# A change to a kernel

A Trainium2 kernel in Tile. Each change is traced through the code before it is run; then its result is given, and at the end why.

## The inputs

From the reference program:

~~~python
D_MODEL = 1024
BATCH = 1
SEQ = 1024
DEPTH = 1
GRID_W = 64
EPS = 1e-6
ATTN_HEADS = 8
ATTN_KV_HEADS = 2
ATTN_HEAD_DIM = 64
ATTN_WIDTH = ATTN_HEADS * ATTN_HEAD_DIM
KV_WIDTH = ATTN_KV_HEADS * ATTN_HEAD_DIM
Q_BLOCK = 128
ROPE_THETA = 10000.0
MLSTM_HEADS = 4
MLSTM_HEAD_DIM = 128
MLSTM_WIDTH = MLSTM_HEADS * MLSTM_HEAD_DIM
MLSTM_CHUNK = 64
CONV_WIDTH = 5
N_GATES = 4 * MLSTM_HEADS
FORGET_BIAS_LO = 3.0
FORGET_BIAS_HI = 6.0
MIX_WIDTH = ATTN_WIDTH + MLSTM_WIDTH
IN_PROJ_WIDTH = ATTN_WIDTH + 2 * KV_WIDTH + 4 * MLSTM_WIDTH + N_GATES
FFN_HIDDEN = 256 * ((8 * D_MODEL + 3 * 256 - 1) // (3 * 256))
HEAD_DIM = 64
MIX_WIDTH_2 = D_MODEL
FOX_HEADS = (MIX_WIDTH_2 // 2) // HEAD_DIM
SWA_Q_HEADS = (MIX_WIDTH_2 // 2) // HEAD_DIM
SWA_KV_HEADS = 2
SWA_GROUP = SWA_Q_HEADS // SWA_KV_HEADS
WINDOW = 128
RMS_EPS = 1e-6
FOX_W = FOX_HEADS * HEAD_DIM
SWA_W = SWA_Q_HEADS * HEAD_DIM
SWA_KV_W = SWA_KV_HEADS * HEAD_DIM
_drawn_inputs = setup_inputs
def setup_inputs(seed=0):
    out = dict(first_inputs(seed))
    for name, value in second_inputs(seed + 1).items():
        if name != "x":
            out[name + "_2"] = value
    return out
def setup_inputs(seed=0):
    import zlib
    import numpy as np
    out = dict(_drawn_inputs(seed))
    spreads = {}
    factors = {'norm_mix_g': 8.0,
     'q_norm_g': 8.0,
     'k_norm_g': 8.0,
     'conv_b': 200.0,
     'mlstm_norm_g': 33.208,
     'norm_ffn_g': 3.961,
     'final_norm_g': 8.108,
     'sinks_2': 64.0,
     'b_ada_2': 5.733,
     'g_pre_2': 3.399,
     'g_post_2': 13.622}
    for name, (base, spread) in spreads.items():
        noise = np.random.default_rng([zlib.crc32(name.encode()), seed]).standard_normal(out[name].shape)
        drawn = base * np.exp(spread * noise) if base else spread * noise
        out[name] = jnp.asarray(drawn.astype(out[name].dtype))
    for name, factor in factors.items():
        out[name] = (out[name] * factor).astype(out[name].dtype)
    return out
~~~

## The kernel

This version passes the check below. Parts that the changes do not touch are left out, as marked.

~~~python
import math
from contextlib import ExitStack
import numpy as np
import concourse.bass as bass
import concourse.tile as tile
from concourse import mybir
F32 = mybir.dt.float32
F32R = mybir.dt.float32r
BF16 = mybir.dt.bfloat16
I32 = mybir.dt.int32
AF = mybir.ActivationFunctionType
ALU = mybir.AluOpType
AX = mybir.AxisListType
PSUM = bass.MemoryType.PSUM
DRAM = bass.MemoryType.DRAM
P = 128
D = 1024
S = 1024
NT = S // P
NK = D // P
# ... lines 21 to 27 left out
class Kernel:
    def __init__(self, tc, ins, out):
        self.tc, self.nc, self.i, self.out = tc, tc.nc, ins, out
    def dbg(self, name, ap):
        if name in DIAG:
            self.nc.sync.dma_start(DIAG[name], ap)
    def pool(self, name, bufs=1, space=None, side=None):
        kw = {"name": name, "bufs": bufs}
        if space is not None:
            kw["space"] = space
        else:
            kw["side"] = side or "right"
            kw["reuse_waits"] = "tile"
        return self.tc.tile_pool(**kw)
    def raw(self):
        return self.wp.tile([P, 1056], F32, name="wr", tag="wr", bufs=2)
    def page(self, src, n, g=None, wide=False):
        nc = self.nc
        raw = self.raw()
        nc.sync.dma_start(raw[:, :n], src)
        if g is not None:
            nc.gpsimd.tensor_tensor(raw[:, :n], raw[:, :n], g[:, :n], op=ALU.mult)
        if wide:
            hi, lo = (self.w2.tile([P, 1056], F32R, name=x, tag=x, bufs=4) for x in ("vh", "vl"))
        else:
            hi, lo = (self.wp.tile([P, 1024], F32R, name=x, tag=x, bufs=2) for x in ("wh", "wl"))
        nc.scalar.activation(hi[:, :n], raw[:, :n], AF.Copy)
        nc.vector.tensor_sub(lo[:, :n], raw[:, :n], hi[:, :n].bitcast(F32))
        return hi, lo
    def split(self, hi, lo, src, scale=1.0):
        nc = self.nc
        nc.scalar.activation(hi, src, AF.Copy, scale=scale)
        if scale == 1.0:
            nc.vector.tensor_sub(lo, src, hi.bitcast(F32))
        else:
            nc.vector.scalar_tensor_tensor(lo, src, scale, hi.bitcast(F32), op0=ALU.mult, op1=ALU.subtract)
    def mm3(self, ps, l, r, first, last):
        mm = self.nc.tensor.matmul
# ... lines 66 to 77 stand in the diff
        nc.gpsimd.tensor_scalar(t, ss, scale, EPS, op0=ALU.mult, op1=ALU.add)
        nc.gpsimd.tensor_tensor(t, t, self.mhalf[:, 0:1].to_broadcast([P, n]), op=ALU.pow)
        return t
    def run(self):
        nc, tc = self.nc, self.tc
        with ExitStack() as st:
            e = st.enter_context
            self.cp = e(self.pool("const", side="left"))
            self.wp = e(self.pool("w", side="left"))
# ... lines 87 to 93 stand in the diff
            self.block2()
    def constants(self):
        nc, cp = self.nc, self.cp
# ... lines 97 to 123 left out
    def cond(self, name):
# ... lines 125 to 129 left out
    def mod_half(self, pool, cond, src, c0, wa=4):
# ... lines 131 to 140 left out
    def mod_col(self, pool, cond, src, j, bias, wa=4):
# ... lines 142 to 150 left out
    def mod_row(self, pool, cond, src, j, bias_src, wa=4):
        nc = self.nc
        d = self.dp.tile([1, D], F32, name=f"drow{j}_{src.tensor.name}")
        for h in range(2):
            c = slice(j * D + h * 512, j * D + (h + 1) * 512)
            acc = self.mod_half(pool, cond, src, c.start, wa)
            ps = self.psB()
            nc.tensor.matmul(ps[0:1, :], self.ones[:, 0:1], acc, start=True, stop=True)
            b = pool.tile([1, 512], F32, name="mb", tag="mb", bufs=1)
            nc.sync.dma_start(b, bias_src[0:1, c])
            nc.vector.tensor_add(b, ps[0:1, :], b)
            nc.sync.dma_start(d[:, h * 512:(h + 1) * 512], b)
        return d
# ... lines 164 to 169 left out
    def h_tiles(self, ks=range(NK), halves=range(2)):
        mk = lambda n: self.hp.tile([P, 512], F32R, name=n, tag="h", bufs=self.hbufs)
        return {(x, k): (mk(f"hh{x}{k}"), mk(f"hl{x}{k}")) for x in halves for k in ks}
    def sumsq(self, pool, x, scale=1.0):
        nc = self.nc
        junk = pool.tile([P, D], F32, name="junk", tag="junk", bufs=1)
        ss = pool.tile([P, 1], F32, name="ss", tag="ss", bufs=2)
        nc.scalar.activation(junk, x, AF.Square, accum_out=ss)
# ... lines 178 to 189 left out
    def proj_tok(self, hT, groups, t):
        c = slice(t % 4 * P, (t % 4 + 1) * P)
        for k in range(NK):
# ... lines 193 to 197 left out
            for ps, r in groups:
                mm(ps, l[1], r[k][0], start=False, stop=(k == NK - 1))
    def proj_T(self, hT, page, half, ps, width=P):
        for k in range(NK):
            s = slice(k * width, (k + 1) * width)
            self.mm3(ps, (page[0][:, s], page[1][:, s]), hT[half, k], k == 0, k == NK - 1)
    def pages_tok(self, src, per, width, wide=True):
        r = []
        for p in range(src.shape[0]):
            hi, lo = self.page(src[p], per * width, wide=wide)
            for q in range(per):
                s = slice(q * width, (q + 1) * width)
                r.append((hi[:, s], lo[:, s]))
        return r
    def block1(self):
        nc, i, dp = self.nc, self.i, self.dp
# ... lines 214 to 222 stand in the diff
            def norm(t):
                x = xs[t]
# ... lines 225 to 227 left out
                nc.vector.tensor_scalar(x, x, r[:, 0:1], None, op0=ALU.mult)
            sc1 = self.mod_col(p0, cond, i["w_ada"], 1, bada, 12)
            for t in range(4):
                norm(t)
            sh1 = self.mod_col(p0, cond, i["w_ada"], 0, bada, 12)
            G1 = self.gcol("norm_mix_g", sc1)
            self.to_hT(p0, xs[:4], 0, G1, sh1, hT)
            for t in range(4, 8):
# ... lines 236 to 265 stand in the diff
        v_d = self.dp.tile([4, P, NT, P], F32, name="v_d")
        gb = p.tile([P, NT, 16], F32, name="gb")
        gbias = p.tile([P, 16], F32, name="gbias")
        nc.sync.dma_start(gbias, i["gate_b"].to_broadcast([P, 16]))
        w = self.pages_tok(i["w_vg"], 2, 528)
        for t in range(NT):
            v = p.tile([P, 512], F32, name="ev", tag="ev", bufs=2)
            for half in range(2):
                ps = self.psC()
                c = slice(half * 264, (half + 1) * 264)
                self.proj_tok(hT, [(ps[:, :264], [(x[:, c], y[:, c]) for x, y in w])], t)
                m = 264 if half == 0 else 248
                nc.scalar.activation(v[:, c.start:c.start + m], ps[:, :m], AF.Copy)
# ... lines 279 to 285 stand in the diff
        ng = p.tile([P, 512], F32, name="ng")
        nc.sync.dma_start(ng, i["mlstm_norm_g"].to_broadcast([P, 512]))
        nc.vector.tensor_scalar(ng, ng, 0.5, None, op0=ALU.mult)
        w = self.pages_tok(i["w_o"], 2, 512)
        for t in range(NT):
            a = self.psC()
            self.proj_tok(hT, [(a, w)], t)
            og = p.tile([P, 512], F32, name="ev", tag="ev", bufs=2)
            nc.scalar.activation(og, a, AF.Tanh, scale=0.5)
# ... lines 295 to 322 stand in the diff
        a, z, z2 = t("lsa"), t("lsz"), t("lsq")
        nc.scalar.activation(a, x, AF.Abs)
        nc.scalar.activation(a, a, AF.Exp, scale=-1.0)
        nc.vector.tensor_scalar(z, a, 2.0, None, op0=ALU.add)
# ... lines 327 to 330 left out
        for j in range(15, 0, -2):
            nc.vector.tensor_mul(out, out, z2)
            nc.vector.tensor_scalar(out, out, 1.0 / j, None, op0=ALU.add)
        nc.vector.scalar_tensor_tensor(out, out, 2.0, z, op0=ALU.mult, op1=ALU.mult)
# ... lines 335 to 338 left out
    def mem_gates(self, p, gb):
        nc = self.nc
        t64 = lambda n: p.tile([P, 64], F32, name=n)
        gv = gb.rearrange("p c (d f h) -> p d c f h", d=2, f=2)
# ... lines 343 to 347 left out
        ps = self.psB()
# ... lines 349 to 357 left out
        for d in range(2):
# ... lines 359 to 374 left out
            for n, c in enumerate(order):
# ... lines 376 to 379 left out
                nc.vector.tensor_tensor_scan(r, zero[:, 0:1].to_broadcast([4, P]), r, mc[:, c:c + 1], op0=ALU.add, op1=ALU.max)
# ... lines 381 to 383 left out
            M = X[:, 0:S]
# ... lines 385 to 390 left out
        nc.scalar.activation(fl, fl, AF.Exp, scale=-1.0)
        mm = p.tile([P, 2, 4, 16], F32, name="mm")
        for d in range(2):
            for h in range(4):
                nc.sync.dma_start(mm[:, d, h, :], md[d][h:h + 1, S:S + 16].to_broadcast([P, 16]))
# ... lines 396 to 401 left out
                                 mm[:, d, :, 8:16].rearrange("p h c -> p c h"))
        nc.scalar.activation(ws, ws, AF.Exp)
# ... lines 404 to 415 stand in the diff
        st = T("st")
        for half in range(2):
            ps = self.psB()
            for c in range(4):
# ... lines 420 to 431 stand in the diff
            nc.scalar.activation(W, W, AF.Exp)
            nc.vector.tensor_mul(W, W, st)
            qw = Mb
            nc.gpsimd.tensor_tensor(qw, g["mm"][:, d, h, 0:8].unsqueeze(2).to_broadcast([P, NT, P]), Mb, op=ALU.subtract)
            nc.scalar.activation(qw, qw, AF.Exp)
            nc.vector.scalar_tensor_tensor(qw, q3, KS, qw, op0=ALU.mult, op1=ALU.mult)
            kw = T("kw")
            for half in range(2):
                ps = self.psB()
                for c in range(4):
                    nc.tensor.transpose(ps[:, c * P:(c + 1) * P], k3[:, half * 4 + c, :], self.ident)
                nc.vector.tensor_tensor(kw[:, half * 4:half * 4 + 4, :], ps.rearrange("p (c t) -> p c t", t=P),
                                        col("ws")[:, half * 4:half * 4 + 4].unsqueeze(2).to_broadcast([P, 4, P]), op=ALU.mult)
            order = list(range(NT)) if d == 0 else list(range(NT - 1, -1, -1))
            C = p.tile([P, NT, 129], F32, name="C", tag="C", bufs=1)
            for n in range(0, NT - 1, 3):
                ps = self.psB()
                cs = order[n:min(n + 3, NT - 1)]
                for x, c in enumerate(cs):
                    nc.tensor.matmul(ps[:, x * 129:(x + 1) * 129], kw[:, c, :], v1[:, c, :], start=True, stop=True)
                for x, c in enumerate(cs):
                    nx = order[n + x + 1]
                    if n + x == 0:
                        nc.vector.tensor_copy(C[:, nx, :], ps[:, 0:129])
                    else:
                        nc.vector.scalar_tensor_tensor(C[:, nx, :], C[:, c, :], g["dec"][:, d, h, c:c + 1],
                                                       ps[:, x * 129:(x + 1) * 129], op0=ALU.mult, op1=ALU.add)
            for n in range(0, NT, 3):
                cs = order[n:min(n + 3, NT)]
                ps = self.psB()
                for x, c in enumerate(cs):
                    o = ps[:, x * 129:(x + 1) * 129]
                    first = c == order[0]
                    nc.tensor.matmul(o, W[:, c, :], v1[:, c, :], start=True, stop=first)
                    if not first:
                        nc.tensor.matmul(o, qw[:, c, :], C[:, c, :], start=False, stop=True)
# ... lines 468 to 477 left out
                for x, c in enumerate(cs):
                    if d == 0:
                        nc.scalar.activation(hsum[:, c, :], psv[:, x, :P], AF.Copy, scale=den[:, x:x + 1])
                    else:
# ... lines 482 to 498 stand in the diff
                nc.tensor.transpose(ps[:, c * P:(c + 1) * P], hsum[:, half * 4 + c, :], self.ident)
            s = slice(half * 512, (half + 1) * 512)
            self.split(yh[:, s], yl[:, s], ps)
        ym = self.dp.tile([2, P, S], F32, name=f"ym_d{h}")
        nc.sync.dma_start(ym[0], yh.bitcast(F32))
        nc.sync.dma_start(ym[1], yl.bitcast(F32))
        self.dbg(f"ymem{h}", yh.bitcast(F32))
        return ym
    def rope_tile(self, p, ps, n, tab, r, half):
# ... lines 508 to 510 left out
        if r is not None:
            xn = p.tile([P, 512], F32, name="xn", bufs=2)
            nc.vector.tensor_tensor(v3(xn), v3(ps), r.unsqueeze(2).to_broadcast([P, n, 64]), op=ALU.mult)
        else:
            xn = p.tile([P, 512], F32, name="xn", bufs=2)
            nc.scalar.activation(xn[:, :w], ps[:, :w], AF.Copy)
        y = p.tile([P, 512], F32, name="yr", bufs=2)
        nc.vector.tensor_tensor(v3(y), v3(xn), tab[:, 0:1, :].to_broadcast([P, n, 64]), op=ALU.mult)
# ... lines 519 to 526 left out
    def q_stack(self, p, y, q_d, t, scale=1.0):
        nc = self.nc
        s = p.tile([P, 8, 2, 64], F32R, name="stk", bufs=2)
        self.split(s[:, :, 0, :], s[:, :, 1, :], y, scale)
        flat = s.rearrange("p h x d -> p (h x d)")
        for half in range(2):
            pt = self.psB()
            for c in range(4):
                hh = half * 4 + c
                nc.tensor.transpose(pt[:, c * P:(c + 1) * P].bitcast(F32R), flat[:, hh * P:(hh + 1) * P], self.identr)
            o = p.tile([P, 4, P], F32, name="qo", bufs=3)
            nc.scalar.activation(o, pt.rearrange("p (h t) -> p h t", t=P), AF.Copy)
            nc.sync.dma_start(q_d[half * 4:half * 4 + 4, :, t * P:(t + 1) * P].rearrange("h p t -> p h t"), o)
    def k_stack(self, p, y, k_d, t):
        nc = self.nc
        s = p.tile([P, 2, 2, 2, 64], F32R, name="stk2", bufs=2)
        self.split(s[:, :, 0, 0, :], s[:, :, 1, 0, :], y)
        nc.gpsimd.tensor_scalar(s[:, :, :, 1, :], s[:, :, :, 0, :].bitcast(F32), 1.0, 1.0, op0=ALU.mult, op1=ALU.mult)
        flat = s.rearrange("p j x y d -> p (j x y d)")
        pt = self.psB()
        for c in range(4):
            nc.tensor.transpose(pt[:, c * P:(c + 1) * P].bitcast(F32R), flat[:, c * P:(c + 1) * P], self.identr)
# ... lines 549 to 559 stand in the diff
                nc.sync.dma_start(t[:, 0, :], i[n].to_broadcast([P, 64]))
                t4 = t.rearrange("p x (a b c) -> p x a b c", b=2, c=16)
                nc.vector.tensor_copy(t4[:, 1], t4[:, 0, :, ::-1, :])
            nc.vector.tensor_scalar(gq, gq, QS, None, op0=ALU.mult)
            for which in range(2):
                w = self.pages_tok(i["w_q"], 2, 512) if which == 0 else self.pages_tok(i["w_kv"], 4, 256, False)
# ... lines 566 to 572 stand in the diff
                    ss = p.tile([P, 8], F32, name="ss8", bufs=2)
                    nc.vector.tensor_reduce(ss[:, :nh], sq[:, :n].rearrange("p (h d) -> p h d", d=64), axis=AX.X, op=ALU.add)
                    r = self.rstd(p, ss[:, :nh], nh, 1.0 / 64, f"a{which}")
                    tab = p.tile([P, 2, 64], F32, name="tab", bufs=2)
                    nc.sync.dma_start(tab, i["rope1"][t])
                    nc.gpsimd.tensor_tensor(tab, tab, gk if which else gq, op=ALU.mult)
                    y = self.rope_tile(p, ps, nh, tab, r, 16)
                    if which == 0:
# ... lines 581 to 597 stand in the diff
                    pt = self.pt_tiles(p, NT)
                    for u in range(2):
                        c = slice((qp * 2 + u) * P, (qp * 2 + u + 1) * P)
                        s = self.psA()
                        for half in range(2):
                            w = slice(half * 512, (half + 1) * 512)
                            nc.tensor.matmul(s[:, w], q[x][:, c], k[0][:, w], start=True, stop=False)
                            nc.tensor.matmul(s[:, w], q[x][:, c], k[1][:, w], start=False, stop=True)
                        nm = p.tile([P, 1], F32, name="nm", tag="nm", bufs=4)
                        nc.vector.tensor_reduce(nm, s, axis=AX.X, op=ALU.max, negate=True)
# ... lines 608 to 620 stand in the diff
        nc.sync.dma_start(pi_, i["positions_2"])
        pos = p.tile([P, NT], F32, name="pos")
# ... lines 623 to 627 left out
        nc.vector.tensor_tensor(ang, pos.unsqueeze(2).to_broadcast([P, NT, 32]), fr.unsqueeze(1).to_broadcast([P, NT, 32]), op=ALU.mult)
# ... lines 629 to 631 left out
        for q in range(4):
            u = 2.0 ** (math.floor(math.log2(rest)) - 6)
            parts.append(math.floor(rest / u) * u)
            rest -= parts[-1]
        parts.append(rest)
        big = 12582912.0
        for w in range(2):
            nc.vector.tensor_scalar(kk, ang, 1 / two_pi, 0.0 if w == 0 else 0.25, op0=ALU.mult, op1=ALU.add)
            nc.vector.tensor_scalar(kk, kk, big, big, op0=ALU.add, op1=ALU.subtract)
            for n, c in enumerate(parts):
                nc.vector.scalar_tensor_tensor(r, kk, -c, ang if n == 0 else r, op0=ALU.mult, op1=ALU.add)
            if w == 1:
                nc.vector.tensor_scalar(r, r, math.pi / 2, None, op0=ALU.add)
            nc.vector.tensor_scalar(r, r, 3.1415925, -3.1415925, op0=ALU.min, op1=ALU.max)
            if w == 0:
                nc.scalar.activation(tab[:, :, 1, 32:], r, AF.Sin)
                nc.vector.tensor_scalar(tab[:, :, 1, 0:32], tab[:, :, 1, 32:], -1.0, None, op0=ALU.mult)
# ... lines 649 to 651 left out
        self.rope2_d = self.dp.tile([NT, P, P], F32, name="rope2_d")
        nc.sync.dma_start(self.rope2_d.rearrange("t p n -> p t n"), tab.rearrange("p t x d -> p t (x d)"))
        self.dbg("rope2", tab)
    def load_r(self, p, ds, tag, bufs=2):
        r = []
        for x, d in enumerate(ds):
            t = p.tile([P, S], F32R, name=f"{tag}{x}", tag=tag, bufs=bufs)
            self.nc.gpsimd.dma_start(t, d.bitcast(F32R))
# ... lines 660 to 670 stand in the diff
        nc.gpsimd.tensor_scalar(pr[:, :w], pr[:, :w], sm[:, 0:1], 1.0, op0=ALU.mult, op1=ALU.mult)
        for k0 in range(0, n, 4):
            m = min(4, n - k0)
            ps = self.psB()
            for c in range(m):
                nc.tensor.transpose(ps[:, c * P:(c + 1) * P], pr[:, (k0 + c) * P:(k0 + c + 1) * P], self.ident)
            d = [x[k0 // 4][:, :m, u * P:(u + 1) * P] for x in pt]
            self.split(d[0], d[1], ps[:, :m * P].rearrange("p (c t) -> p c t", t=P))
    def pv(self, pt, n0, n1, V):
        nc = self.nc
        o = self.psB()
        for kt in range(n1):
            c = slice(0 if kt < n0 else P, 256)
            for x in range(2):
                nc.tensor.matmul(o[:, c], V(kt), pt[x][kt // 4][:, kt % 4, c], start=(kt == 0 and x == 0), stop=(kt == n1 - 1 and x == 1))
        return o
    def join(self, p, O):
        nc = self.nc
        f = p.tile([P, 256], F32, name="of", tag="of", bufs=2)
        nc.scalar.activation(f[0:64, :], O[0][64:128, :256], AF.Copy)
        nc.vector.tensor_add(f[0:64, :], O[0][0:64, :256], f[0:64, :])
        nc.scalar.activation(f[64:128, :], O[1][0:64, :256], AF.Copy)
        nc.vector.tensor_add(f[64:128, :], O[1][64:128, :256], f[64:128, :])
        return f
# ... lines 695 to 698 left out
    def out_groups(self, yT, src, post):
        mm = self.nc.tensor.matmul
        n = 0
        for ch in range(2):
            w = self.pages_tok(src[ch], 2, 512)
            for half in range(2):
                if n % 2 == 0:
# ... lines 706 to 712 stand in the diff
                        l = [x[:, t * P:(t + 1) * P] for x in yT[half, k]]
# ... lines 714 to 728 stand in the diff
        hT = {}
        with self.pool("o1") as p:
            g1 = self.row(p, g1_d, "g1")
            for t in range(NT):
                nc.sync.dma_start(self.x2[t], i["x"][t * P:(t + 1) * P, :])
            xh = []
            sc2 = self.mod_col(p, cond, i["w_ada"], 4, bada)
            sh2 = self.mod_col(p, cond, i["w_ada"], 3, bada)
            G2 = self.gcol("norm_ffn_g", sc2)
            def post(t, ch, ps):
                c = slice(ch * 512, (ch + 1) * 512)
                m = p.tile([P, 512], F32, name="mix", bufs=2)
                nc.vector.tensor_mul(m, ps, g1[:, c])
                x = self.x2[t]
                nc.vector.tensor_add(x[:, c], x[:, c], m)
                if ch == 1:
                    self.dbg(f"x2_{t}", x)
                    ss = self.sumsq(p, x)
                    r = self.rstd(p, ss, 1, 1.0 / D, "n")
                    n = p.tile([P, D], F32, name="xh", bufs=4)
                    nc.vector.tensor_scalar(n, x, r[:, 0:1], None, op0=ALU.mult)
                    xh.append(n)
                    if t % 4 == 3:
                        hT.update(self.h_tiles(halves=[t // 4]))
                        self.to_hT(p, xh[-4:], t // 4, G2, sh2, hT)
            self.out_groups(yT, i["w_out"], post)
        return hT
# ... lines 756 to 812 left out
    def block2(self):
        nc, i, dp = self.nc, self.i, self.dp
        x_d = dp.tile([NT, P, D], F32, name="x_d")
        self.left.close()
        V = self.left.enter_context(self.pool("v2", side="left")).tile([P, NT, 2, P], F32R, name="V2")
        hst = ExitStack()
        self.hp, self.hbufs = hst.enter_context(self.pool("h3", side="left")), 32
        hT = {}
        with self.pool("n2") as p:
# ... lines 822 to 824 left out
            for t in range(NT):
                x = self.x2[t]
                r = self.rstd(p, self.sumsq(p, x), 1, 1.0 / D, "n")
                nc.vector.scalar_tensor_tensor(x, x, r[:, 0:1], fg, op0=ALU.mult, op1=ALU.mult)
                nc.sync.dma_start(x_d[t], x)
                self.dbg(f"x4_{t}", x)
                r = self.rstd(p, self.sumsq(p, x), 1, 1.0 / D, "n")
                n = p.tile([P, D], F32, name="xh", bufs=4)
                nc.vector.tensor_scalar(n, x, r[:, 0:1], None, op0=ALU.mult)
                xh.append(n)
                if t % 4 == 3:
# ... lines 836 to 841 stand in the diff
        self.right.close()
        qf_d = dp.tile([8, P, S], F32, name="qf_d")
# ... lines 844 to 849 stand in the diff
            with self.pool("fox") as p:
                nb = p.tile([P, P], BF16, name="nband")
                nc.vector.tensor_scalar(nb, self.band[:, P:], -1.0, None, op0=ALU.mult)
                for hp in range(4):
                    self.proj_qkf(bg, hT, hp, qf_d, kf_d)
                    self.fox_pair(p, hp, nb, qf_d, kf_d, vf_d, c_d, of_d[hp])
                for c in range(8):
                    self.proj_z(bg, hT, c, z_d[c])
            hst.close()
            self.hp, self.hbufs = self.left.enter_context(self.pool("h4", side="left")), 32
            yT = {}
            with self.pool("swa") as p:
                self.swa(p, V, qs_d, ks_d, z_d, yT)
                for c in range(4):
                    o = p.tile([P, S], F32, name="go", bufs=2)
                    z = p.tile([P, S], F32, name="gz", bufs=2)
                    nc.sync.dma_start(o, of_d[c])
                    nc.sync.dma_start(z, z_d[c])
                    y = self.h_tiles(ks=[c])
                    yT.update(y)
                    nc.gpsimd.tensor_tensor(o, o, z, op=ALU.mult)
# ... lines 871 to 876 stand in the diff
        nc, i = self.nc, self.i
        vf_d = self.dp.tile([8, P, NT, P], F32, name="vf_d")
        c_d = self.dp.tile([8, S], F32, name="c_d")
# ... lines 880 to 883 left out
        for t in range(NT):
            ab = self.psA()
# ... lines 886 to 889 left out
            for x, ps in enumerate((a, b)):
                self.split(vs[:, 4 * x:4 * x + 4, 0:64], vs[:, 4 * x:4 * x + 4, 64:],
# ... lines 892 to 896 left out
        rows = p.tile([8, S], F32, name="frow")
        for half in range(2):
            ps = self.psB()
# ... lines 900 to 902 left out
            nc.scalar.activation(rows[:, half * 512:(half + 1) * 512], ps[0:8, :], AF.Copy)
        nc.vector.tensor_tensor_scan(rows, self.ones[0:8, 0:1].to_broadcast([8, S]), rows, 0.0, op0=ALU.mult, op1=ALU.add)
        nc.sync.dma_start(c_d, rows)
        self.dbg("cum", rows)
        return vf_d, c_d
    def qkv2(self, p, hT, V):
        nc, i = self.nc, self.i
        qs_d = self.dp.tile([8, P, S], F32, name="qs_d")
        ks_d = self.dp.tile([4, P, S], F32, name="ks_d")
        self.rope2_tables(p)
        for which in (1, 0):
# ... lines 914 to 920 stand in the diff
                y = self.rope_tile(p, ps, nh, tab, None, 32)
                if which == 0:
                    self.q_stack(p, y, qs_d, t, QS)
                else:
                    self.k_stack(p, y, ks_d, t)
                    self.split(V[:, t, :, 0:64], V[:, t, :, 64:128], ps[:, 128:256].rearrange("p (j d) -> p j d", d=64), 0.5)
        return qs_d, ks_d
    def proj_qkf(self, p, hT, hp, qf_d, kf_d):
        nc = self.nc
        for m in range(2):
            page = self.page(self.i["w_zqk"][8 + 2 * hp + m], 1024)
            for half in range(2):
                ps = self.psC()
                self.proj_T(hT, page, half, ps)
                cs = slice(half * 512, (half + 1) * 512)
                hi = p.tile([P, 512], F32R, name="shi", bufs=2)
                lo = p.tile([P, 512], F32R, name="slo", bufs=2)
                self.split(hi, lo, ps, -QS if m == 0 else 1.0)
                hf, lf = hi.bitcast(F32), lo.bitcast(F32)
                for x in range(2):
                    h = 2 * hp + x
                    r = slice(x * 64, (x + 1) * 64)
# ... lines 943 to 949 left out
    def proj_z(self, p, hT, c, dst):
        nc = self.nc
        page = self.page(self.i["w_zqk"][c], 1024)
        for half in range(2):
# ... lines 954 to 959 left out
    def fox_pair(self, p, hp, nb, qf_d, kf_d, vf_d, c_d, of_d):
# ... lines 961 to 972 left out
        for qp in range(4):
            O = []
            for x in range(2):
                pt = self.pt_tiles(p, 2 * qp + 2)
                for u in range(2):
# ... lines 978 to 982 left out
                    for k0 in range(0, w, 512):
                        ks = slice(k0, min(k0 + 512, w))
# ... lines 985 to 990 left out
                    nc.vector.tensor_tensor_reduce(out=sp[:, :w], in0=s[:, :w], in1=cb[x][:, :w], op0=ALU.add, op1=ALU.min,
                                                   scale=1.0, scalar=1e30, accum_out=nm)
# ... lines 993 to 1012 left out
    def swa_block(self, p, b, j, q, k, V, z, y, sk, nsk):
# ... lines 1014 to 1018 left out
        ks = slice((b - 1 + first) * P, (b + 1) * P)
# ... lines 1020 to 1029 left out
        pr = p.tile([P, 4, 256], F32, name="pr4", bufs=3)
# ... lines 1031 to 1039 left out
        for kt in range(n):
# ... lines 1041 to 1043 left out
            pt = [p.tile([P, 512], F32R, name=f"ps{a}", tag="pts", bufs=6) for a in range(2)]
# ... lines 1045 to 1081 left out
def arrays_of(v):
    A = np.ascontiguousarray
# ... lines 1084 to 1101 left out
    qk = chunks(w[:, 768:1792])
# ... lines 1103 to 1105 left out
    cw = np.concatenate([f["conv_w"][0], f["conv_b"]], 0).reshape(6, 8, P)
# ... lines 1107 to 1113 left out
    qa, ka, va, fa, za, qb, kb, vb, zb = (w[:, s[n]:s[n + 1]] for n in range(9))
    r["w_vf"] = tok(np.concatenate([va, fa], 1), 2)
# ... lines 1116 to 1118 left out
    r["w_zqk"] = A(np.concatenate([chunks(za), chunks(zb), np.stack([q, k], 1).reshape(8, P, D)], 0))
    r["positions_2"] = A(f["positions_2"].reshape(NT, P).T)
    t = np.arange(S)
    fr = (np.float32(10000.0) ** (-np.arange(0, 32, 2, dtype=np.float32) / np.float32(32))).astype(np.float32)
    tab = np.zeros((S, 2, 2, 2, 16), np.float32)
# ... lines 1124 to 1127 left out
    r["rope1"] = A(tab.reshape(NT, P, 2, 64))
    r["freq2"] = (np.float32(10000.0) ** (-np.arange(32, dtype=np.float32) / np.float32(32))).astype(np.float32).reshape(1, 32)
    return r
def kernel(**inputs):
    import concourse.bacc as _bacc
    import concourse.tile as _tile
    from concourse.bass_utils import run_bass_kernel_spmd as _run
    nc = _bacc.Bacc("TRN2", target_bir_lowering=False, num_devices=1)
    arrays, aps = {}, {}
    for name, a in arrays_of(inputs).items():
        arrays[f"in_{name}_dram"] = a
        aps[name] = nc.dram_tensor(f"in_{name}_dram", a.shape, mybir.dt.from_np(a.dtype), kind="ExternalInput").ap()
    out = nc.dram_tensor("out_0_dram", (S, D), F32, kind="ExternalOutput").ap()
    with _tile.TileContext(nc) as tc:
        Kernel(tc, aps, out).run()
    r = _run(nc, [arrays], core_ids=[0])
    return r.results[0]["out_0_dram"].reshape(1, S, D)
~~~

## The check

Each version is built for the chip and then run in the instruction-level simulator with its race detector on. The run must end, and the outputs must be finite and agree with the reference within bounds. A version can fail by a data race, a semaphore race, a deadlock, NaN or inf, wrong values, a read of memory that it has not written, or a refusal by the build. The simulator fills memory that was never written with NaN and refuses most reads of bytes that still belong to an earlier tile. Tile gives a tile its slot at its first write; tiles of one tag take their slots in the order in which the code first writes them, while other ready work may be reordered; a deadlock over slots is found when the kernel is built. The race detector takes semaphore waits and drains, with what follows from them, as order. Queue order serves between TensorE's matmuls and transposes, except in the row-tile case below; on another engine it does not order a compute instruction's write after an earlier compute instruction's read, whatever the distance. It also counts as data races, when nothing orders them, two engines on one PSUM bank and 32-partition quadrant, reads included; two matmuls from different row tiles of one tiling mode into one bank and quadrant; and two Pool instructions in which different Q7 cores both read or both write the same 16 partitions, the cores being counted from each operand's start partition. A wait on an engine's compute instruction covers its earlier compute instructions. Most reads of SBUF or PSUM bytes last written under another tensor's name are refused, padding included.

## Change 1, to the kernel above

~~~diff
--- before.py
+++ after.py
@@ -66,12 +66,18 @@
         mm(ps, l[0], r[0], start=first, stop=False)
         mm(ps, l[0], r[1], start=False, stop=False)
         mm(ps, l[1], r[0], start=False, stop=last)
+    def banks(self, **n):
+        self.pst.close()
+        self.pn = n
+        self.pp = self.pst.enter_context(self.tc.tile_pool(name="ps_" + "".join(n), bufs=1, space=PSUM, reuse_waits="tile"))
+    def ps(self, tag):
+        return self.pp.tile([P, 1024 if tag == "A" else 512], F32, name="ps" + tag, tag=tag, bufs=self.pn[tag])
     def psA(self):
-        return self.pp.tile([P, 1024], F32, name="psA", tag="A", bufs=2)
+        return self.ps("A")
     def psB(self):
-        return self.pp.tile([P, 512], F32, name="psB", tag="B", bufs=3)
+        return self.ps("B")
     def psC(self):
-        return self.pp.tile([P, 512], F32, name="psC", tag="C", bufs=1)
+        return self.ps("C")
     def rstd(self, pool, ss, n, scale, tag):
         nc = self.nc
         t = pool.tile([P, n], F32, name=f"rs_{tag}", tag=f"rs_{tag}", bufs=2)
@@ -87,7 +93,8 @@
             self.left = e(ExitStack())
             self.right = e(ExitStack())
             self.w2 = self.right.enter_context(self.pool("w2"))
-            self.pp = e(self.pool("ps", space=PSUM))
+            self.pst = e(ExitStack())
+            self.banks(B=4, C=4)
             self.dp = e(self.pool("dram", space=DRAM))
             self.constants()
             self.block1()
@@ -214,9 +221,7 @@
         cond = self.cond("c")
         bada = self.cp.tile([P, 48], F32, name="bada")
         nc.sync.dma_start(bada, i["b_ada_c"])
-        V = self.left.enter_context(self.pool("v1", side="left")).tile([P, NT, 2, P], F32R, name="V1")
-        hst = ExitStack()
-        self.hp, self.hbufs = hst.enter_context(self.pool("h1", side="left")), 32
+        self.hp, self.hbufs = self.left.enter_context(self.pool("h1", side="left")), 32
         hT = self.h_tiles()
         with self.pool("p0") as p0:
             xs = [p0.tile([P, D], F32, name="x0", tag="x0", bufs=4) for t in range(NT)]
@@ -236,30 +241,30 @@
                 norm(t)
             self.to_hT(p0, xs[4:], 1, G1, sh1, hT)
         self.dbg("hT0", hT[0, 0][0].bitcast(F32))
-        with ExitStack() as st:
-            e = st.enter_context
-            bg = e(self.pool("bg1"))
-            q_d, k_d = self.qkv1(hT, V)
-            ap = e(self.pool("a1"))
-            ya_d = self.attn1(ap, V, q_d, k_d)
-            v_d, g = self.proj_vg(bg, hT)
-            cw = bg.tile([P, 8, 6], F32, name="cw")
+        with self.pool("a1p") as p:
+            g1_d = self.mod_row(p, cond, i["w_ada"], 2, i["b_ada"])
+            q_d, k_d, v1_d = self.qkv1(p, hT)
+        with self.pool("mem") as p:
+            v_d, gb = self.proj_vg(p, hT)
+            cw = p.tile([P, 8, 6], F32, name="cw")
             nc.sync.dma_start(cw, i["conv"])
             nc.vector.tensor_scalar(cw, cw, 0.5, None, op0=ALU.mult)
-            qk_d = [dp.tile([P, S], F32, name=f"qk_d{n}") for n in range(8)]
-            for n in range(2):
-                self.conv_chunk(bg, hT, cw, n, qk_d[n])
-            og_d = self.proj_o(bg, hT)
-            for n in range(2, 8):
-                self.conv_chunk(bg, hT, cw, n, qk_d[n])
-            hst.close()
+            qk = [self.conv_pair(p, hT, cw, 0)]
+            og_d = self.proj_o(p, hT)
+            g = self.mem_gates(p, gb)
             ym_d = []
-            with self.pool("mem", side="left") as p:
-                g1_d = self.mod_row(p, cond, i["w_ada"], 2, i["b_ada"])
-                for h in range(4):
-                    ym_d.append(self.mem_head(p, h, qk_d, v_d, og_d, g))
+            for h in range(4):
+                if h < 3:
+                    qk.append(self.conv_pair(p, hT, cw, h + 1))
+                ym_d.append(self.mem_head(p, h, qk[h], v_d, og_d, g))
         self.left.close()
-        hT = self.out1(ya_d + ym_d, g1_d, cond, bada)
+        self.hp, self.hbufs = self.left.enter_context(self.pool("h2", side="left")), 32
+        self.banks(A=2, B=4)
+        self.npt = 10
+        with self.pool("a1") as p:
+            yT = self.attn1(p, q_d, k_d, v1_d, ym_d)
+        self.banks(A=2, B=4)
+        hT = self.out1(yT, g1_d, cond, bada)
         self.ffn(hT, cond)
     def proj_vg(self, p, hT):
         nc, i = self.nc, self.i
@@ -279,7 +284,7 @@
                 if half:
                     nc.vector.tensor_add(gb[:, t, :], ps[:, 248:264], gbias)
             nc.sync.dma_start(v_d[:, :, t, :].rearrange("h p d -> p h d"), v.rearrange("p (h d) -> p h d", h=4))
-        return v_d, self.mem_gates(p, gb)
+        return v_d, gb
     def proj_o(self, p, hT):
         nc, i = self.nc, self.i
         og_d = self.dp.tile([4, P, NT, P], F32, name="og_d")
@@ -295,28 +300,28 @@
             nc.vector.scalar_tensor_tensor(og, og, 1.0, ng, op0=ALU.add, op1=ALU.mult)
             nc.sync.dma_start(og_d[:, :, t, :].rearrange("h p d -> p h d"), og.rearrange("p (h d) -> p h d", h=4))
         return og_d
-    def conv_chunk(self, p, hT, cw, n, dst):
-        nc = self.nc
-        page = self.page(self.i["w_qk"][n], 1024)
-        xp = p.tile([P, S + 4], F32, name="xp", tag="xp", bufs=1)
-        nc.vector.memset(xp[:, 0:2], 0.0)
-        nc.vector.memset(xp[:, S + 2:], 0.0)
-        for half in range(2):
-            ps = self.psC()
-            self.proj_T(hT, page, half, ps)
-            nc.scalar.activation(xp[:, 2 + half * 512:2 + (half + 1) * 512], ps, AF.Copy)
-        for half in range(2):
-            o = half * 512
-            y = p.tile([P, 512], F32, name="yc", tag="yc", bufs=1)
-            nc.scalar.activation(y, xp[:, o:o + 512], AF.Identity, scale=cw[:, n, 0:1], bias=cw[:, n, 5:6])
+    def conv_pair(self, p, hT, cw, h):
+        nc = self.nc
+        r = []
+        for n in (2 * h, 2 * h + 1):
+            page = self.page(self.i["w_qk"][n], 1024)
+            xp = p.tile([P, S + 4], F32, name="xp", tag="xp", bufs=1)
+            nc.vector.memset(xp[:, 0:2], 0.0)
+            nc.vector.memset(xp[:, S + 2:], 0.0)
+            for half in range(2):
+                ps = self.psC()
+                self.proj_T(hT, page, half, ps)
+                nc.scalar.activation(xp[:, 2 + half * 512:2 + (half + 1) * 512], ps, AF.Copy)
+            y = p.tile([P, S], F32, name="y" + "qk"[n % 2], bufs=2)
+            nc.scalar.activation(y, xp[:, 0:S], AF.Identity, scale=cw[:, n, 0:1], bias=cw[:, n, 5:6])
             for j in range(1, 5):
-                nc.vector.scalar_tensor_tensor(y, xp[:, o + j:o + j + 512], cw[:, n, j:j + 1], y, op0=ALU.mult, op1=ALU.add)
-            t = p.tile([P, 512], F32, name="ev", tag="ev", bufs=2)
+                nc.vector.scalar_tensor_tensor(y, xp[:, j:j + S], cw[:, n, j:j + 1], y, op0=ALU.mult, op1=ALU.add)
+            t = xp[:, 0:S]
             nc.scalar.activation(t, y, AF.Tanh)
             nc.vector.scalar_tensor_tensor(y, t, 1.0, y, op0=ALU.add, op1=ALU.mult)
-            nc.sync.dma_start(dst[:, o:o + 512], y)
-            if half == 0:
-                self.dbg(f"conv{n}", y)
+            self.dbg(f"conv{n}", y[:, :512])
+            r.append(y)
+        return r
     def log1p_exp_neg_abs(self, p, out, x, n, tag):
         nc = self.nc
         t = lambda name: p.tile([P, n], F32, name=f"{name}{tag}")
@@ -404,12 +409,10 @@
         for n, v in (("b", b), ("acol", a), ("fl", fl), ("ws", ws)):
             self.dbg("g_" + n, v)
         return {"a": a, "fl": fl, "ws": ws, "mm": mm, "dec": dec, "md": md}
-    def mem_head(self, p, h, qk_d, v_d, og_d, g):
+    def mem_head(self, p, h, qk, v_d, og_d, g):
         nc = self.nc
         T = lambda name, bufs=1: p.tile([P, NT, P], F32, name=name, tag=name, bufs=bufs)
-        q3, k3 = T("yq", 2), T("yk", 2)
-        nc.sync.dma_start(q3.rearrange("p c t -> p (c t)"), qk_d[2 * h])
-        nc.sync.dma_start(k3.rearrange("p c t -> p (c t)"), qk_d[2 * h + 1])
+        q3, k3 = (x.rearrange("p (c t) -> p c t", t=P) for x in qk)
         v1 = p.tile([P, NT, 129], F32, name="v1", tag="v1", bufs=2)
         nc.gpsimd.memset(v1[:, :, 128:129], 1.0)
         nc.sync.dma_start(v1[:, :, :P], v_d[h])
@@ -420,12 +423,12 @@
                 cc = half * 4 + c
                 nc.tensor.matmul(ps[:, c * P:(c + 1) * P], k3[:, cc, :], q3[:, cc, :], start=True, stop=True)
             nc.scalar.activation(st[:, half * 4:half * 4 + 4, :], ps.rearrange("p (c t) -> p c t", t=P), AF.Copy, scale=KS)
-        hsum = T("hsum")
+        hsum = T("hsum", 2)
         for d in range(2):
             col = lambda name: g[name].rearrange("p (d c h) -> p d c h", d=2, h=4)[:, d, :, h]
-            Mb = T("Mb")
+            Mb = T("Mb", 2)
             nc.sync.dma_start(Mb, g["md"][d][h:h + 1, 0:S].rearrange("o (c t) -> o c t", t=P).to_broadcast([P, NT, P]))
-            W = T("W")
+            W = T("W", 2)
             nc.gpsimd.tensor_tensor(W, col("a").unsqueeze(2).to_broadcast([P, NT, P]), Mb, op=ALU.subtract)
             nc.gpsimd.affine_select(out=W, in_=W, pattern=[[0, NT], [1 if d == 0 else -1, P]], compare_op=ALU.is_ge,
                                     fill=NEG, base=0, channel_multiplier=-1 if d == 0 else 1)
@@ -482,17 +485,17 @@
                         nc.vector.scalar_tensor_tensor(hsum[:, c, :], psv[:, x, :P], den[:, x:x + 1], hsum[:, c, :],
                                                        op0=ALU.mult, op1=ALU.add)
         self.dbg(f"hsum{h}", hsum)
-        og = p.tile([P, NT, P], F32, name="og", tag="kw", bufs=1)
+        og = p.tile([P, NT, P], F32, name="og", bufs=1)
         nc.sync.dma_start(og, og_d[h])
         ss = p.tile([P, NT], F32, name="mss", tag="mss", bufs=2)
-        junk = T("W")
+        junk = T("W", 2)
         for c in range(NT):
             nc.scalar.activation(junk[:, c, :], hsum[:, c, :], AF.Square, accum_out=ss[:, c:c + 1])
         r = self.rstd(p, ss, NT, 1.0 / P, "m")
         for c in range(NT):
             nc.vector.scalar_tensor_tensor(hsum[:, c, :], hsum[:, c, :], r[:, c:c + 1], og[:, c, :], op0=ALU.mult, op1=ALU.mult)
         yh = p.tile([P, S], F32R, name="yh", tag="st", bufs=1)
-        yl = p.tile([P, S], F32R, name="yl", tag="Mb", bufs=1)
+        yl = p.tile([P, S], F32R, name="yl", tag="Mb", bufs=2)
         for half in range(2):
             ps = self.psB()
             for c in range(4):
@@ -549,11 +552,12 @@
         o = p.tile([P, 4, P], F32, name="qo", bufs=3)
         nc.scalar.activation(o, pt.rearrange("p (h t) -> p h t", t=P), AF.Copy)
         nc.sync.dma_start(k_d[:, :, t * P:(t + 1) * P].rearrange("h p t -> p h t"), o)
-    def qkv1(self, hT, V):
+    def qkv1(self, p, hT):
         nc, i, dp = self.nc, self.i, self.dp
         q_d = dp.tile([8, P, S], F32, name="q_d")
         k_d = dp.tile([4, P, S], F32, name="k_d")
-        with self.pool("a1p") as p:
+        v_d = dp.tile([P, NT, 256], F32, name="v1_d")
+        if True:
             gq = p.tile([P, 2, 64], F32, name="gq")
             gk = p.tile([P, 2, 64], F32, name="gk")
             for t, n in ((gq, "q_norm_g"), (gk, "k_norm_g")):
@@ -566,7 +570,7 @@
                 nh = 8 if which == 0 else 2
                 n = nh * 64
                 for t in range(NT):
-                    ps = self.psB() if t % 2 else self.psC()
+                    ps = self.psB()
                     self.proj_tok(hT, [(ps if which == 0 else ps[:, :256], w)], t)
                     sq = p.tile([P, 512], F32, name="sq", bufs=2)
                     nc.scalar.activation(sq[:, :n], ps[:, :n], AF.Square)
@@ -581,17 +585,22 @@
                         self.q_stack(p, y, q_d, t)
                     else:
                         self.k_stack(p, y, k_d, t)
-                        self.split(V[:, t, :, 0:64], V[:, t, :, 64:128], ps[:, 128:256].rearrange("p (j d) -> p j d", d=64))
-        return q_d, k_d
-    def attn1(self, p, V, q_d, k_d):
-        nc = self.nc
-        ya_d = []
+                        v = p.tile([P, 2, P], F32R, name="va", bufs=2)
+                        self.split(v[:, :, 0:64], v[:, :, 64:128], ps[:, 128:256].rearrange("p (j d) -> p j d", d=64))
+                        nc.sync.dma_start(v_d[:, t, :], v.rearrange("p j d -> p (j d)").bitcast(F32))
+        return q_d, k_d, v_d
+    def attn1(self, p, q_d, k_d, v_d, ym_d):
+        nc = self.nc
+        V = p.tile([P, NT, 2, P], F32R, name="V1")
+        nc.gpsimd.dma_start(V.rearrange("p t j d -> p t (j d)"), v_d.bitcast(F32R))
+        yT = {}
         for hp in range(4):
             j = hp // 2
             if hp % 2 == 0:
-                k = self.load_r(p, [k_d[2 * j], k_d[2 * j + 1]], "k")
-            q = self.load_r(p, [q_d[2 * hp], q_d[2 * hp + 1]], "q")
-            ya_d.append(self.dp.tile([2, P, S], F32, name=f"ya_d{hp}"))
+                k = self.load_r(p, [k_d[2 * j], k_d[2 * j + 1]], "k", 4)
+            q = self.load_r(p, [q_d[2 * hp], q_d[2 * hp + 1]], "q", 4)
+            y = self.h_tiles(ks=[hp])
+            yT.update(y)
             for qp in range(4):
                 O = []
                 for x in range(2):
@@ -608,13 +617,17 @@
                         self.soft(p, s, nm, NT, u, pt)
                     O.append(self.pv(pt, NT, NT, lambda kt: V[:, kt, j, :]))
                 f = self.join(p, O)
-                y = [p.tile([P, 256], F32R, name=f"yo{x}", bufs=2) for x in range(2)]
-                self.split(y[0], y[1], f)
+                yy = y[qp // 2, hp]
+                c = slice(qp % 2 * 256, (qp % 2 + 1) * 256)
+                self.split(yy[0][:, c], yy[1][:, c], f)
+            self.dbg(f"yT{hp}", y[0, hp][0][:, :256].bitcast(F32))
+        for h in range(4):
+            y = self.h_tiles(ks=[4 + h])
+            yT.update(y)
+            for half in range(2):
                 for x in range(2):
-                    nc.sync.dma_start(ya_d[hp][x][:, qp * 256:(qp + 1) * 256], y[x].bitcast(F32))
-                if qp == 0:
-                    self.dbg(f"yT{hp}", y[0].bitcast(F32))
-        return ya_d
+                    nc.gpsimd.dma_start(y[half, 4 + h][x], ym_d[h][x][:, half * 512:(half + 1) * 512].bitcast(F32R))
+        return yT
     def rope2_tables(self, p):
         nc, i = self.nc, self.i
         pi_ = p.tile([P, NT], I32, name="pos_i")
@@ -660,11 +673,11 @@
             r.append(t)
         return r
     def pt_tiles(self, p, n):
-        return [[p.tile([P, 4, 256], F32R, name=f"pt{x}", tag="pt", bufs=6) for k in range(0, n, 4)] for x in range(2)]
+        return [[p.tile([P, 4, 256], F32R, name=f"pt{x}", tag="pt", bufs=self.npt) for k in range(0, n, 4)] for x in range(2)]
     def soft(self, p, s, nm, n, u, pt, scale=1.0):
         nc = self.nc
         w = n * P
-        pr = s if scale < 0 else p.tile([P, S], F32, name="pr", tag="pr", bufs=2)
+        pr = s if scale < 0 else p.tile([P, S], F32, name="pr", tag="pr", bufs=4)
         sm = p.tile([P, 1], F32, name="sm", tag="sm", bufs=4)
         nc.scalar.activation(pr[:, :w], s[:, :w], AF.Exp, bias=nm[:, 0:1], scale=scale, accum_out=sm)
         nc.vector.reciprocal(sm, sm)
@@ -706,7 +719,7 @@
                     a, b = self.psA(), self.psA()
                     ps = [a[:, :512], a[:, 512:], b[:, :512], b[:, 512:]]
                 else:
-                    ps = [self.psB(), self.psB(), self.psB(), self.psC()]
+                    ps = [self.psB() for _ in range(4)]
                 n += 1
                 for k in range(NK):
                     for t in range(4):
@@ -714,15 +727,8 @@
                         self.mm3(ps[t], l, w[k], k == 0, k == NK - 1)
                 for t in range(4):
                     post(half * 4 + t, ch, ps[t])
-    def out1(self, y_d, g1_d, cond, bada):
+    def out1(self, yT, g1_d, cond, bada):
         nc, i = self.nc, self.i
-        self.hp, self.hbufs = self.left.enter_context(self.pool("h2", side="left")), 32
-        yT = {}
-        for half in range(2):
-            for k in range(NK):
-                yT.update(self.h_tiles(ks=[k], halves=[half]))
-                for x in range(2):
-                    nc.gpsimd.dma_start(yT[half, k][x], y_d[k][x][:, half * 512:(half + 1) * 512].bitcast(F32R))
         self.xst = ExitStack()
         xp = self.xst.enter_context(self.pool("x2"))
         self.x2 = [xp.tile([P, D], F32, name=f"x2_{t}") for t in range(NT)]
@@ -836,6 +842,7 @@
                     hT.update(self.h_tiles(halves=[t // 4]))
                     self.to_hT(p, xh[-4:], t // 4, G, self.sh_b, hT)
         self.xst.close()
+        self.banks(A=1, B=4, C=2)
         with self.pool("b2p") as p:
             vf_d, c_d = self.proj_vf(p, hT)
             qs_d, ks_d = self.qkv2(p, hT, V)
@@ -844,6 +851,8 @@
         kf_d = dp.tile([8, 2, P, S], F32, name="kf_d")
         of_d = [dp.tile([P, S], F32, name=f"of_d{c}") for c in range(4)]
         z_d = [dp.tile([P, S], F32, name=f"z_d{c}") for c in range(8)]
+        self.npt = 6
+        self.banks(A=2, B=3, C=1)
         with ExitStack() as st:
             e = st.enter_context
             bg = e(self.pool("bg2"))
@@ -871,6 +880,7 @@
                     for half in range(2):
                         self.split(y[half, c][0], y[half, c][1], o[:, half * 512:(half + 1) * 512])
                     self.dbg(f"fox{c}", y[0, c][0].bitcast(F32))
+        self.banks(A=2, B=4)
         self.w2 = self.right.enter_context(self.pool("w2b"))
         self.out2(yT, x_d)
     def proj_vf(self, p, hT):
@@ -914,7 +924,7 @@
             w = self.pages_tok(i["w_qs"], 2, 512) if which == 0 else self.pages_tok(i["w_kvs"], 4, 256, False)
             nh = 8 if which == 0 else 2
             for t in range(NT):
-                ps = self.psB() if t % 2 else self.psC()
+                ps = self.psB()
                 self.proj_tok(hT, [(ps if which == 0 else ps[:, :256], w)], t)
                 tab = p.tile([P, 2, 64], F32, name="tab", bufs=2)
                 nc.sync.dma_start(tab.rearrange("p x d -> p (x d)"), self.rope2_d[t])
~~~

### Trace

1. The hunks in order.
 - `banks`/`ps`: the PSUM pool is reopened per phase; `self.pn` gives the bufs of tags A, B and C.
 - `run`: the phase starts with B=4, C=4.
 - `block1`: `V1` leaves the left side; phases a1p, mem, a1 and out1 run in turn; h1, then h2, on the left.
 - `proj_vg`: returns `gb`; `mem_gates` moves after `proj_o`.
 - `conv_pair`: q and k stay in SBUF (`yq`, `yk`, bufs 2).
 - `mem_head`: `hsum`, `Mb`, `W` get bufs 2; `og` gets its own tag.
 - `qkv1`: V goes through DRAM `v1_d`.
 - `attn1`: V is reloaded, k/q have bufs 4, results go into `h_tiles`, and `ym_d` is loaded.
 - `pt_tiles`/`soft`: bufs `self.npt` (10, later 6), and `pr` bufs 4.
 - `out_groups`: four psB. `out1`: yT arrives as an argument.
 - `block2`/`qkv2`: `banks` calls, npt 6, psB only.

2. PSUM sizes. A tag-A tile is 1024 fp32, 4 KiB, two banks; B and C take one each. B=4,C=4 is 8. A=2,B=4 is 4+4=8. A=1,B=4,C=2 is 2+4+2=8. A=2,B=3,C=1 is 8. By these bufs every phase fits in the eight banks.

3. Does a phase ask for a tag it lacks? In B/C, `mod_row`, `mem_gates` and `mem_head` use psB; `proj_vg` and `conv_pair` use psC. In A/B, `attn1` uses psA and psB and `out_groups` now has `[self.psB() for _ in range(4)]`. `proj_vf` takes `self.psA()` in A=1. The body of `ffn` and parts of `to_hT` and `proj_o` are left out, so their tags are not settled here.

4. `conv_pair`. `xp` is written at columns 0:2, 1026:1028 and both 512 halves before `AF.Identity` reads 0:1024; tap j=4 reads 4:1028, all written. `t = xp[:, 0:S]` is overwritten after the taps under the same tile, so Tile orders it. For `yq` at two slots: h=0 and h=1 fill them, and the third is first written before `mem_head(1)`, waiting only for `mem_head(0)`. No cycle arises.

5. `mem_head` tags. `Mb` takes d=0, d=1, then `yl`; two slots rotate, and each earlier holder's readers stand earlier in the code. `W` takes d=0, d=1, `junk` likewise. `yh` follows `st`, whose last reader is the d=1 multiply. These close.

6. `v1_d`. `va` is written whole: 0:64 and 64:128 for both j by `split`; one DMA per t writes `v_d[:, t, :]`, and `V` is loaded after all eight in tracked DRAM. The bitcast keeps the four-byte size, so no cast DMA arises.

7. `h_tiles` order in `attn1`. `h_tiles(ks=[hp])` makes four tiles; 8 calls make 32, the whole of `hbufs`. The removed loop in `out1` filled half 0 first, then half 1. Now first writes go k by k: half 0, half 1. In `out1`, after ch=1, half=0, `to_hT` wants 16 slots. Freed by then are the 16 tiles `yT[0,k]`; `yT[1,k]` still waits for ch=1, half=1. Slots come from a free pool, so 16 free ones suffice. If slots were handed out strictly in turn, the oldest sixteen would include `yT[1,0..3]`, and the half-1 matmuls could stand behind work needing them. That is a possible deadlock, not certain.

8. SBUF in the mem phase. Fixed parts: h1 is 32 x 2048 = 65536. `w` is wr 2 x 4224 = 8448 plus wh and wl 2 x 4096 each, total 24832. `w2` is vh and vl 4 x 4224 each, 33792. Sum 124160. The mem pool: gb 512, gbias 64, ev 4096, cw 192, xp 4160, yq and yk 16384, ng 2048, v1 8256, st 4096, hsum, Mb and W 8192 each, kw 4096, C 4128, og 4096: 76704. Together 200864, before constants and the gate tiles. The former attention phase came to about 200768 by the same sum (V1 8192, bg1 13120, a1 55296) with the same gate tiles and constants. Growth is small, so the sum decides nothing.

9. SBUF in the a1 phase. Which pools are open? `self.left.close()` drops h1; h2 opens at once with 65536. `w` (24832) is open. `w2` sits in `self.right`, whose `close()` stands in `block2`, after `attn1`; its 33792 stays. Fixed parts again 124160.
 The a1 pool:
 - `V1`: 8 x 2 x 128 x 4 = 8192.
 - `k`, bufs 4, [P, 1024] F32R: 16384. `q` the same: 16384.
 - `pt`, [P, 4, 256] F32R of 4096, `self.npt = 10`: 40960.
 - `pr`, [P, 1024] F32 of 4096, bufs 4: 16384. In `attn1` `self.soft(p, s, nm, NT, u, pt)` has scale 1.0, so `pr` is really allocated.
 - `of`: 2 x 1024 = 2048. `nm` and `sm` are small.
 Sum 100352. Together 124160 + 100352 = 224512 bytes, without `const` (`bada`, `ident`, `identr`, `band` and others).

10. The limit. The Trainium skill's SBUF page gives 224 KiB active per partition on trn2, less 16 KiB of DMA-descriptor scratch, about 208 KiB usable, which is 212992 bytes. The sum exceeds that by 11520 before `const`. Could any term be absent? `k` and `q` each have at least four tiles over hp=0..3, `pt` gets four per call over 32 calls, and `w2` was filled by `pages_tok` earlier and stays open. None falls away. Only with the scratch not reserved, 229376 bytes, would it fit, with 4864 left for `const`; `const` cannot be formed from the printed lines.

11. Remaining places. In `block2`, npt returns to 6 before fox, and `banks(A=2, B=3, C=1)` restores the former layout. `banks(A=2, B=4)` before `out2` matches `out_groups`. The PSUM reopenings reuse banks through tracked tiles with `reuse_waits="tile"`. Nothing new there.

12. Weighing. The space total of the a1 phase is fixed by shapes and bufs and is met while the kernel is built. The slot order in step 7 is only possible. The forecast is a refusal for lack of SBUF in pool a1; the doubt lies in whether the 16 KiB scratch is really withheld, since the total would just fit in the full 224 KiB.

Verdict before the run: the build refuses it (chance of passing: 40 in 100).

### Result

The version was refused by the build.

~~~text
ValueError: Not enough space for pool "a1" with 98.25 kb per partition, max_allocated=0 in MemoryType.SB. There was 82.6875 kb per partition left
  Pool allocated at kernel.py:264
  line 1152, in kernel: Kernel(tc, aps, out).run()
  line 89, in run: with ExitStack() as st:
~~~

## Trying a fix

Steps 9 and 10 found this. The message's 98.25 kb, or 100608 bytes, is step 9's 100352 plus 256 for `nm` and `sm`; 82.6875 kb, or 84672 bytes, is what was left. A repair must free 15936 bytes inside "a1": two `pt` slots and two `pr` slots give 16384.

~~~diff
--- before.py
+++ after.py
@@ -261,5 +261,5 @@
         self.hp, self.hbufs = self.left.enter_context(self.pool("h2", side="left")), 32
         self.banks(A=2, B=4)
-        self.npt = 10
+        self.npt = 8
         with self.pool("a1") as p:
             yT = self.attn1(p, q_d, k_d, v1_d, ym_d)
@@ -678,5 +678,5 @@
         nc = self.nc
         w = n * P
-        pr = s if scale < 0 else p.tile([P, S], F32, name="pr", tag="pr", bufs=4)
+        pr = s if scale < 0 else p.tile([P, S], F32, name="pr", tag="pr", bufs=2)
         sm = p.tile([P, 1], F32, name="sm", tag="sm", bufs=4)
         nc.scalar.activation(pr[:, :w], s[:, :w], AF.Exp, bias=nm[:, 0:1], scale=scale, accum_out=sm)
~~~

Pool "a1" falls to 84224 bytes, 82.25 kb, against 82.6875 kb, so it fits with 448 bytes spare. One `pt_tiles(p, NT)` call takes four `pt` tiles, so eight slots still hold two calls, and `pr` returns to its former two. No slot cycle arises from either. The hidden risk is step 7: the `h` tiles are now first written k by k, and `out1` needs sixteen of them back before the last group. Slots from a free pool make that work. Chance of passing: 77 in 100.

The patched version passed the check.

The run confirms that the freed bytes let pool `a1` fit and that no slot deadlock or race follows; the patched version was not run on a chip. It cures the fault. It gives up the two added `pr` slots and two of the four added `pt` slots; one hunk alone was not run. Another place is `load_r`: two bufs for `k` and `q` would free as much. The bytes need not come from inside "a1", as the try says: `w2` holds 33792 bytes and no line of `attn1` uses it, so closing it for that phase and opening it again before `out1` would also leave room. Neither was run. That `h` slots come from a free pool is not shown separately.

## Why change 1 failed

The rule comes from the message: a pool must fit in what the pools still open beside it leave of each partition. Before the change, attention held six `pt` slots and two each of `k`, `q` and `pr`, and that kept it within its space, although `w2` was open then as well: the printed lines close `self.right` only in `block2`.

On a chip. The build refuses this version, so no program exists and nothing reaches a chip.

The trace in hindsight. The forecast was right. Step 9 decided it, with step 10 setting the sum against 212992. Step 6 is false: "so no cast DMA arises". The Trainium skill's DMA page says a float32r destination always casts; the load is legal because `nc.gpsimd` issues it, and of the issuing engines only GpSimd may cast. The doubt about the 16 KiB scratch is not fully settled: 84672 left plus 124160 counted is 208832, so a 212992 limit leaves 4160 for the rest, likely constants, and a 229376 limit would leave 20544; the constants are not all printed. The possible deadlock of step 7 rested on a guess about slot order; the patched version keeps that `h_tiles` order and builds. Step 3 is false on `proj_o`: its lines all stand in the kernel and the diff, and `a = self.psC()` settles its tag as C. For `ffn` and `to_hT` the lines are indeed left out.

To carry over. When a change adds or enlarges tiles in a pool, raises its bufs, or keeps another pool open beside it, add that pool's tags in bytes together with every pool still open at that point, including ones closed only in a later method, and compare with about 208 KiB per partition on trn2.
